# One layer block: mixed token mixers, cross-attention, feed-forward, convolution and MLP

A Trainium2 kernel in Tile, and a series of changes to it. Each change is traced through the code, then its result is given.

The kernel keeps 256 tokens feature-major in `H` and passes them through token mixers, gated branches, cross-attention, a feed-forward block, a convolution block and a final MLP. `Stream.sub` loads each weight block of `unit` and `unit_tok` by DMA from the sync queue, and ScalarE and VectorE split it into a high and a low `F32R` part. `unit` and `unit_tok` accumulate high-high, high-low and low-high products in PSUM `main` tiles, which occupy one bank each up to the cross-attention and two banks each from the feed-forward block on. VectorE, ScalarE and GpSimd scale, activate and sum the results, while the generator `gemv` is advanced by `tick` to compute the modulation vector `mod` in between. Slots of tagged pools and the dependencies traced between instructions order writers and readers.

## The inputs

The reference program's inputs, by name, type and shape:

~~~text
x: float32 [1, 256, 2048]
mem: float32 [1, 256, 2048]
norm_mix: float32 [1, 2048]
w_in: float32 [1, 2048, 12560]
dn_conv: float32 [1, 4, 3072]
dn_a_log: float32 [1, 8]
dn_dt_bias: float32 [1, 8]
dn_norm: float32 [1, 128]
swa_sinks: float32 [1, 8]
w_br_dn: float32 [1, 1024, 2048]
w_br_swa: float32 [1, 512, 2048]
w_br_sb: float32 [1, 512, 2048]
w_o: float32 [1, 2048, 2048]
norm_xattn: float32 [1, 2048]
norm_mem: float32 [1, 2048]
w_xq: float32 [1, 2048, 512]
w_xkv: float32 [1, 2048, 1024]
w_xo: float32 [1, 512, 2048]
norm_ffn: float32 [1, 2048]
w_up: float32 [1, 2048, 8192]
ffn_conv: float32 [1, 3, 8192]
w_down: float32 [1, 4096, 2048]
norm_final: float32 [2048]
c_2: float32 [1, 2048]
norm1_g_2: float32 [1, 2048]
norm2_g_2: float32 [1, 2048]
mod_w_2: float32 [1, 2048, 12288]
mod_b_2: float32 [1, 12288]
mlp_w1_2: float32 [1, 2048, 8192]
mlp_w2_2: float32 [1, 8192, 2048]
conv_w_in_2: float32 [1, 2048, 4096]
conv_b_in_2: float32 [1, 4096]
conv_dw_w_2: float32 [1, 31, 2048]
conv_dw_b_2: float32 [1, 2048]
conv_ln_g_2: float32 [1, 2048]
conv_ln_b_2: float32 [1, 2048]
conv_w_out_2: float32 [1, 2048, 2048]
conv_b_out_2: float32 [1, 2048]
moba_w_qkv_2: float32 [0, 2048, 6144]
moba_q_g_2: float32 [0, 128]
moba_k_g_2: float32 [0, 128]
moba_w_o_2: float32 [0, 2048, 2048]
fox_w_in_2: float32 [0, 2048, 8208]
fox_b_f_2: float32 [0, 16]
fox_q_g_2: float32 [0, 128]
fox_k_g_2: float32 [0, 128]
fox_w_o_2: float32 [0, 2048, 2048]
~~~

## The kernel

This version passes the check below. Parts that the changes do not touch are left out, as marked.

~~~python
import math
from contextlib import ExitStack
import numpy as np
import concourse.bass as bass
import concourse.tile as tile
from concourse import mybir
F32 = mybir.dt.float32
F32R = mybir.dt.float32r
AF = mybir.ActivationFunctionType
ALU = mybir.AluOpType
AX = mybir.AxisListType
PSUM = bass.MemoryType.PSUM
D = 2048
T = 256
EPS = 1e-6
SWA_ORDER = [0, 4, 1, 5, 2, 6, 3, 7]
PAR = {}
_at = 0
for _n, _c in [
    ("nxat", 16), ("nmem", 16), ("nffn", 16), ("nfin", 16), ("dnconv", 96), ("dnnorm", 1),
    ("ffnconv", 192), ("n1", 16), ("n2", 16), ("b_in", 32), ("dww", 496), ("dwb", 16), ("lng", 16),
    ("lnb", 16), ("bout", 16), ("modb", 96), ("c", 16), ("alog", 8), ("dtb", 8), ("sinks", 8),
]:
    PAR[_n] = (_at, _c)
    _at += _c
NPAR = _at
CST = {}
_at = 0
for _n, _c in [("ident", 128), ("ones", 128), ("k", 8), ("fold", 32)]:
    CST[_n] = (_at, _c)
    _at += _c
NCST = _at
CS1 = {}
_at = 0
for _n, _c in [
    ("tri", 128), ("m0", 128), ("lvl", 640), ("causal", 128), ("dist0", 128), ("dist1", 256), ("negm", 384), ("rtri", 128),
]:
    CS1[_n] = (_at, _c)
    _at += _c
NCS1 = _at
def shape_constants():
    a = np.zeros((128, NCST), np.float32)
    b = np.zeros((128, NCS1), np.float32)
    def put(arr, table, name, val):
        o, c = table[name]
        arr[:, o : o + c] = np.asarray(val, np.float32).reshape(128, c)
    p = np.arange(128)
    put(a, CST, "ident", np.eye(128))
    put(a, CST, "ones", np.ones((128, 128)))
    k = np.zeros((128, 8))
    k[:, 0] = EPS
    k[:, 1] = -0.5 * math.log(128.0)
    k[:, 2] = math.log(0.5)
    put(a, CST, "k", k)
    put(a, CST, "fold", np.tile(np.eye(32), (4, 1)))
    r, c = p[:, None], p[None, :]
    put(b, CS1, "tri", r <= c)
    put(b, CS1, "m0", (r // 2 == c // 2) & (r > c))
    lvl = np.zeros((128, 5, 128))
    for l in range(5):
        s = 1 << l
        lvl[:, l] = (r // (2 * s) == c // (2 * s)) & ((r // s) % 2 == 0) & ((c // s) % 2 == 1)
    put(b, CS1, "lvl", lvl)
    put(b, CS1, "causal", (c >= r) * 128.0 ** -0.5)
    big = 1e30
    q = p[:, None]
    d0 = q - p[None, :]
    put(b, CS1, "dist0", np.where(d0 >= 0, d0, big))
    d1 = q + 128 - np.arange(256)[None, :]
    put(b, CS1, "dist1", np.where((d1 >= 0) & (d1 < 128), d1, big))
    diag = np.where(p[:, None] < p[None, :], 0.0, -big)
    put(b, CS1, "negm", np.concatenate([diag, np.zeros((128, 128)), diag], 1))
    put(b, CS1, "rtri", p[:, None] >= p[None, :])
    return a, b
def build(tc, I, out, dbg=None, stop=None):
    nc = tc.nc
    V, A, G, PE, SY = nc.vector, nc.scalar, nc.gpsimd, nc.tensor, nc.sync
    MUL, ADD, SUB, MAX, MIN = ALU.mult, ALU.add, ALU.subtract, ALU.max, ALU.min
    dbg = dbg or {}
    root = ExitStack()
    def open_pool(name, bufs=1, space=None, stack=root, reuse=True):
        kw = dict(name=name, bufs=bufs)
        if space is not None:
            kw["space"] = space
        elif reuse:
            kw["reuse_waits"] = "tile"
        return stack.enter_context(tc.tile_pool(**kw))
    def dump(name, ap):
        if name in dbg:
            SY.dma_start(dbg[name], ap)
    def f(ap):
        return ap.bitcast(F32)
    def bc(ap, n):
        return ap.unsqueeze(1).to_broadcast([ap.shape[0], n, ap.shape[1]])
    def bcl(ap, n):
        return ap.unsqueeze(2).to_broadcast([ap.shape[0], ap.shape[1], n])
# ... lines 97 to 101 left out
    par = cp.tile([128, NPAR], F32, name="par")
    cst = cp.tile([128, NCST], F32, name="cst")
    def P(name, i=0, n=1):
        o = PAR[name][0] + i
        return par[:, o : o + n]
    def C0(name):
        o, c = CST[name]
        return cst[:, o : o + c]
    ident, ones = C0("ident"), C0("ones")
    ones_r = cp.tile([128, 128], F32R, name="ones_r")
    K_EPS, K_LNS, K_LNH = (C0("k")[:, i : i + 1] for i in range(3))
    XA = cp.tile([128, 2, 16, 258], F32R, name="XA")
    H = cp.tile([128, 16, 256], F32, name="H")
    def rstd_tile(name):
        return cp.tile([128, 256], F32, name=name, tag="rstd", bufs=2)
    def side(name, shape=(128, 512)):
        return pp.tile(list(shape), F32, name=name, tag="side", bufs=3)
    def main(name):
        return pmain.tile([128, 2, 256], F32, name=name, tag="main", bufs=3)
    def att(name):
        return pmain.tile([128, 512], F32, name=name, tag="att", bufs=2)
    class Stream:
        def __init__(self):
            self.n, self.early, self.then = 0, {}, {}
        def ahead(self, ap):
            self.early[self.key(ap)] = self.sub(ap)
        def key(self, ap):
            return ap.tensor.name, ap.offset
        def sub(self, ap):
            if self.key(ap) in self.early:
                return self.early.pop(self.key(ap))
            i = self.n
            self.n += 1
            raw = ring.tile([128, 4, 256], F32, name=f"raw{i}", tag="raw", bufs=RAW)
            self.load = SY.dma_start(raw.rearrange("p a b -> p (a b)"), ap)
            hi = ring.tile([128, 4, 256], F32R, name=f"whi{i}", tag="whi", bufs=HI)
            lo = ring.tile([128, 4, 256], F32R, name=f"wlo{i}", tag="wlo", bufs=LO)
            A.copy(hi, raw)
            V.tensor_tensor(lo, raw, f(hi), op=SUB)
            self.then.pop(i, lambda: None)()
            return hi, lo
    RAW, HI, LO = 4, 3, 3
    W = Stream()
    def unit(ps, w, subs, X, kt0=0, n=256, wide=True):
        one = ps.shape[2] <= 256
        if wide and not one:
            for si, s in enumerate(subs):
                hi, lo = W.sub(w[s])
                for q in range(4):
                    kt = kt0 + si * 4 + q
                    both = X(slice(0, 2), kt)[:, :, :256]
                    for j in range(2):
                        wh, wl = hi[:, q, j * 128 : j * 128 + 128], lo[:, q, j * 128 : j * 128 + 128]
                        PE.matmul(ps[:, j].rearrange("p (a b) -> p a b", a=2), wh, both, start=si == 0 and q == 0, stop=False)
                        PE.matmul(ps[:, j, :256], wl, both[:, 0], start=False, stop=si == len(subs) - 1 and q == 3)
            U = W.spare(f"wide{W.n}")
            A.copy(U, ps[:, :, 256:])
            V.tensor_tensor(ps[:, :, :256], ps[:, :, :256], U, op=ADD)
            return
        for si, s in enumerate(subs):
            hi, lo = W.sub(w[s])
            for q in range(4):
                kt = kt0 + si * 4 + q
                st = si == 0 and q == 0
                sp = si == len(subs) - 1 and q == 3
                xh, xl = X(0, kt)[:, :n], X(1, kt)[:, :n]
                for j in range(2):
                    wh, wl = hi[:, q, j * 128 : j * 128 + 128], lo[:, q, j * 128 : j * 128 + 128]
                    PE.matmul(ps[:, j, :n], wh, xh, start=st and not (one and j), stop=False)
                    PE.matmul(ps[:, j, :n], wh, xl, start=False, stop=False)
                    PE.matmul(ps[:, j, :n], wl, xh, start=False, stop=sp and (j == 1 or not one))
    def unit_tok(ps, w, subs, X):
        for si, s in enumerate(subs):
            hi, lo = W.sub(w[s])
            for q in range(4):
                kt = si * 4 + q
                st, sp = kt == 0, kt == len(subs) * 4 - 1
                for t in range(2):
                    xh, xl = (X(i, kt)[:, t * 128 : t * 128 + 128] for i in range(2))
                    PE.matmul(ps[:, t, :256], xh, hi[:, q], start=st and t == 0, stop=False)
                    PE.matmul(ps[:, t, :256], xh, lo[:, q], start=False, stop=False)
                    PE.matmul(ps[:, t, :256], xl, hi[:, q], start=False, stop=sp and t == 1)
    def of(t):
        return lambda i, kt: t[:, i, kt, :]
    def split_scaled(dst, kt, src, g):
        A.activation(dst[:, 0, kt, :256], src, AF.Copy, scale=g)
        V.scalar_tensor_tensor(dst[:, 1, kt, :256], src, g, f(dst[:, 0, kt, :256]), op0=MUL, op1=SUB)
    class Stats:
        def __init__(self, pool, name, tag="sacc", sqtag="ssq", engine=None, bufs=2):
            self.pool, self.name, self.n, self.sqtag, self.engine = pool, name, 0, sqtag, engine
            self.bufs = bufs
            self.acc = pool.tile([128, 2, 256], F32, name=name + "_acc", tag=tag, bufs=1)
        def add(self, src, scale=None, add=None):
            if self.n == 0:
                sq = self.acc
            else:
                sq = self.pool.tile([128, 2, 256], F32, name=f"{self.name}_sq{self.n}", tag=self.sqtag, bufs=self.bufs)
            if self.engine is not None:
                self.engine.tensor_tensor(sq, src, src, op=MUL)
            elif scale is None:
                A.activation(sq, src, AF.Square)
            else:
                for j in range(2):
                    A.activation(sq[:, j], src[:, j], AF.Square, scale=scale[j])
            if self.n:
                (add or G).tensor_tensor(self.acc, self.acc, sq, op=ADD)
            self.n += 1
        def total(self, whole=False):
            ps = side(self.name + "_ps")
            if whole:
                for j in range(2):
                    PE.matmul(ps[:, :256], ones, self.acc[:, j], start=j == 0, stop=j == 1)
                return ps[:, :256]
            hi = self.pool.tile([128, 2, 256], F32R, name=self.name + "_hi", tag=self.sqtag, bufs=self.bufs)
            lo = self.pool.tile([128, 2, 256], F32R, name=self.name + "_lo", tag=self.sqtag, bufs=self.bufs)
            A.copy(hi, self.acc)
            V.tensor_tensor(lo, self.acc, f(hi), op=SUB)
            for i in range(4):
                PE.matmul(ps[:, :256], ones_r, (hi, lo)[i // 2][:, i % 2], start=i == 0, stop=i == 3)
            return ps[:, :256]
        def token_columns(self, dst):
            ps = side(self.name + "_pc")
            for t in range(2):
                for j in range(2):
                    PE.matmul(ps[:, t : t + 1], self.acc[:, j, t * 128 : t * 128 + 128], ones[:, :1], start=j == 0, stop=j == 1)
            self.rsqrt(dst, ps[:, :2], 1.0 / D)
        def rsqrt(self, dst, src, scale):
            A.activation(dst, src, AF.Ln, bias=K_EPS, scale=scale)
            A.activation(dst, dst, AF.Exp, scale=-0.5)
        def rstd(self, dst):
            self.rsqrt(dst, self.total(), 1.0 / D)
            return dst
# ... lines 234 to 236 left out
    cs1 = p1b.tile([128, NCS1], F32, name="cs1")
    nmix = p1.tile([128, 16], F32, name="nmix")
    def C1(name):
        o, c = CS1[name]
        return cs1[:, o : o + c]
# ... lines 242 to 246 left out
    rxt = p1.tile([128, 2], F32, name="rxt")
    def load_x(i):
        hb = H[:, 2 * i : 2 * i + 2, :]
        SY.dma_start(hb, I["xT"][:, 2 * i : 2 * i + 2, :])
        for kt in (2 * i, 2 * i + 1):
            split_scaled(XA, kt, H[:, kt, :], nmix[:, kt : kt + 1])
    def rest():
        load_x(7)
        W.ahead(wi[17][0])
        with tc.issue_after(W.load.ins):
            SY.dma_start(cst, I["cst"])
            A.copy(ones_r, ones)
            SY.dma_start(par, I["par"])
        for i in range(8):
            stx.add(H[:, 2 * i : 2 * i + 2, :])
        stx.rstd(rx)
        stx.token_columns(rxt)
# ... lines 264 to 269 left out
    Y = H
    def scaled(dst, ps, r):
        V.tensor_tensor(dst, ps[:, :, :256], bc(r, 2), op=MUL)
    def log_exp_next():
        tc.keep_in_program_order(A.preload_act_table_set("natural_log_exp_and_others"))
    def sigmoid_into(dst, x):
        A.activation(dst, x, AF.Exp, scale=-1.0)
        V.tensor_scalar(dst, dst, 3e38, None, op0=MIN)
        A.activation(dst, dst, AF.Ln, bias=1.0)
        A.activation(dst, dst, AF.Exp, scale=-1.0)
    def silu_into(dst, x, y, name):
        e = p1.tile([128, 2, 256], F32, name=name + "_e", tag="sil", bufs=3)
        sigmoid_into(e, x)
        V.tensor_tensor(dst, x, e, op=MUL)
    def dn_unit(u, blocks, dst, name):
        ps = main(name)
        unit(ps, wi[u], range(4), XAf)
        U = p1.tile([128, 2, 259], F32, name=name + "_u", tag="cu", bufs=2)
        G.memset(U[:, :, 0:3], 0.0)
        scaled(U[:, :, 3:259], ps, rx)
        acc = p1.tile([128, 2, 256], F32, name=name + "_a", tag="ca", bufs=2)
        more = p1.tile([128, 2, 256], F32, name=name + "_m", tag="sil", bufs=3)
# ... lines 292 to 298 left out
        silu_into(dst, acc, None, name)
    def column_sums(ps, src, hi, lo):
        A.copy(hi, src)
        G.tensor_tensor(lo, src, f(hi), op=SUB)
        PE.matmul(ps, ones_r, hi, start=True, stop=False)
        PE.matmul(ps, ones_r, lo, start=False, stop=True)
    def unit_length(q, name):
        flat = q.rearrange("p w c -> p (w c)")
        sq = p1.tile([128, 512], F32, name=name + "_s", tag="sil", bufs=3)
        hi = p1.tile([128, 512], F32R, name=name + "_h", tag="sil", bufs=3)
        lo = p1.tile([128, 512], F32R, name=name + "_l", tag="ca", bufs=2)
        G.tensor_tensor(sq, flat, flat, op=MUL)
        ps = side(name)
        column_sums(ps, sq, hi, lo)
        rs = p1.tile([128, 512], F32, name=name + "_r", tag="sil", bufs=3)
        A.activation(rs, ps, AF.Ln, bias=K_EPS)
        A.activation(rs, rs, AF.Exp, scale=-0.5)
        V.tensor_tensor(flat, flat, rs, op=MUL)
    def dn_project(gr, fill=iter(())):
        qk = p1.tile([128, 4, 2, 256], F32, name=f"qk{gr}", tag="qk", bufs=2)
        v = p1.tile([128, 4, 256], F32, name=f"v{gr}", tag="v", bufs=2)
# ... lines 320 to 331 left out
    def dn_core(gr, qk, v):
        n_ = f"g{gr}"
        hs = slice(4 * gr, 4 * gr + 4)
        def tmp(name, shape, tag, bufs=1, dtype=F32):
            return p1.tile(list(shape), dtype, name=name + n_, tag=tag, bufs=bufs)
        GB = []
# ... lines 338 to 348 left out
        E = tmp("E", (128, 2, 4, 128), "E")
        ET = tmp("ET", (128, 2, 4, 128), "ET")
# ... lines 351 to 387 left out
        X = tmp("X", (128, 8, 128), "X")
        VV = tmp("VV", (128, 8, 128), "VV")
# ... lines 390 to 422 left out
            def tiles(name):
                return [side(f"{name}{c}{o.start}{n_}")[o].rearrange("p (m c) -> p m c", m=512 // c)[:, :8] for o in ups]
# ... lines 425 to 446 left out
        S = tmp("S", (128, 4, 128), "kbg")
# ... lines 448 to 471 left out
    def dn_finish(gr, v):
        n_ = f"f{gr}"
        hs = slice(4 * gr, 4 * gr + 4)
        def tmp(name, shape, tag, dtype=F32):
            return p1.tile(list(shape), dtype, name=name + n_, tag=tag)
# ... lines 477 to 489 left out
    def z_units():
        for i in range(4):
            ps = main(f"z{i}")
            unit(ps, wi[12 + i], range(4), XAf)
            U = p1.tile([128, 2, 256], F32, name=f"z{i}_u", tag="ca", bufs=2)
            scaled(U, ps, rx)
            silu_into(Y[:, 2 * i : 2 * i + 2], U, None, f"z{i}")
    sixw = p1b.tile([128, 6, 256], F32, name="swa6", tag="six", bufs=2)
# ... lines 498 to 507 left out
    def swa_attention():
        six = sixw
        vtok = p1b.tile([128, 2, 128], F32, name="swavt")
# ... lines 511 to 514 left out
        for t in range(2):
            nk = 128 * (t + 1)
            dist = C1(f"dist{t}")
            for u in range(2):
                n_ = f"{t}{u}"
                pu = slice(64 * u, 64 * u + 64)
                s = p1b.tile([128, 4, 256], F32, name="s" + n_, tag="sw", bufs=3)
# ... lines 522 to 529 left out
                mx = p1b.tile([128, 4, 4], F32, name="mx" + n_, tag="mx", bufs=2)
# ... lines 531 to 542 left out
                pT = p1b.tile([128, 2, 4, 128], F32, name="pT" + n_, tag="sw", bufs=3)
# ... lines 544 to 554 left out
    def sb_units(hh):
        six = p1b.tile([128, 6, 256], F32, name=f"sb6{hh}", tag="six", bufs=2)
        for i in range(2):
            ps = main(f"sbqk{hh}{i}")
            unit(ps, wi[19 + 2 * hh + i], range(4), XAf)
            scaled(six[:, 2 * i : 2 * i + 2], ps, rx)
        ps = main(f"sbv{hh}")
        unit_tok(ps, wi[23 + hh], range(4), XAf)
        for t in range(2):
            A.activation(six[:, 4 + t], ps[:, t, :256], AF.Copy, scale=rxt[:, t : t + 1])
        return six
    def sb_attention(hh):
        six = sb_units(hh)
        for i in range(2):
# ... lines 569 to 573 left out
            zt = p1b.tile([128, 2, 384], F32, name="zt" + n_, tag="sw", bufs=3)
# ... lines 575 to 592 left out
    def weave(*chains):
        chains = list(chains)
        while chains:
            chains = [c for c in chains if next(c, c) is not c]
    def chain(*parts):
        for p in parts:
            yield from p
# ... lines 600 to 608 left out
    abT = p1.tile([16, 256], F32, name="abT", tag="D1")
# ... lines 610 to 613 left out
    ab = p1.tile([128, 2, 16], F32, name="ab")
    V.tensor_copy(ab.rearrange("p a b -> p (a b)"), pat[:, :32])
    sm = p1.tile([128, 10, 16], F32, name="sm")
    def S16(i):
        return sm[:, i].rearrange("p (t h) -> p t h", t=2)
# ... lines 619 to 625 left out
    ea = p1.tile([128, 8], F32, name="ea")
# ... lines 627 to 654 left out
    if stop == "mix":
        sm1.close()
        root.close()
        return
    late = open_pool("late")
    def operand(name):
        stack = ExitStack()
        return open_pool(name, stack=stack).tile([128, 2, 16, 256], F32R, name=name), stack
    XC, sC = operand("XC")
    XB, sB = operand("XB")
    XBf, XCf = of(XB), of(XC)
    mod = late.tile([128, 96], F32, name="mod")
    cs = late.tile([128, 16], F32, name="cs")
    def ev(name):
        return late.tile([128, 2, 256], F32, name=name, tag="ev", bufs=7)
    W.spare = ev
    def gemv():
        sigmoid_into(cs, P("c", 0, 16))
        V.tensor_tensor(cs, cs, P("c", 0, 16), op=MUL)
        for gi in range(12):
            acc = [late.tile([128, 1024], F32, name=f"macc{gi}_{i}", tag=f"macc{i}") for i in range(2)]
            for kt in range(16):
                raw = late.tile([128, 1024], F32, name=f"mw{gi}_{kt}", tag="mw", bufs=3)
                SY.dma_start(raw, I["mod_w"][kt * 128 : kt * 128 + 128, gi * 1024 : gi * 1024 + 1024])
                ck = cs[:, kt : kt + 1]
                if kt == 0:
                    V.tensor_scalar(acc[0], raw, ck, None, op0=MUL)
                elif kt == 1:
                    A.activation(acc[1], raw, AF.Copy, scale=ck)
                elif kt % 2 == 0:
                    V.scalar_tensor_tensor(acc[0], raw, ck, acc[0], op0=MUL, op1=ADD)
                else:
                    A.activation(raw, raw, AF.Copy, scale=ck)
                    G.tensor_tensor(acc[1], acc[1], raw, op=ADD)
                if kt < 15:
                    yield
            G.tensor_tensor(acc[0], acc[0], acc[1], op=ADD)
            V.transpose(acc[1], acc[0])
            part = late.tile([128, 32], F32, name=f"mpart{gi}", tag="mpart", bufs=2)
            V.tensor_reduce(part, acc[1].rearrange("p (a b) -> p a b", b=32), axis=AX.X, op=ADD)
            ps = side(f"mod{gi}")
            for b in range(4):
                PE.matmul(ps[32 * b : 32 * b + 32, :8], C0("fold"), part[:, b : 32 : 4], start=True, stop=True)
            V.tensor_tensor(mod[:, gi * 8 : gi * 8 + 8], ps[:, :8], P("modb", gi * 8, 8), op=ADD)
            yield
    modulation = gemv()
    def tick(n):
        for _ in range(n):
            next(modulation, None)
    def split_plain(dst, src, scale=None):
        A.activation(dst(0), src, AF.Copy, scale=1.0 if scale is None else scale)
        if scale is None:
            V.tensor_tensor(dst(1), src, f(dst(0)), op=SUB)
        else:
            V.scalar_tensor_tensor(dst(1), src, scale, f(dst(0)), op0=MUL, op1=SUB)
    def blocks(t, lo, hi):
        return lambda i: t[:, i, lo:hi, :256]
    for i in range(4):
        split_plain(blocks(XC, 4 * i, 4 * i + 4), Y[:, 4 * i : 4 * i + 4])
    G.dma_start(H, I["xT"])
    def gates(n):
        th = []
        for i in range(3):
            ps = main(f"gate{n}_{i}")
            unit(ps, wi[25 + 3 * n + i], range(4), XAf)
            U = ev(f"gu{n}_{i}")
            scaled(U, ps, rx)
            if n < NEXP:
                sigmoid_into(U, U)
            else:
                A.activation(U, U, AF.Tanh, scale=0.5)
                if n == 7 and i == 2:
                    log_exp_next()
            th.append(U)
            if n:
                tick(2)
        return th
    NEXP = 2
    ahead = gates(0)
    for n in range(8):
        th = ahead
        if n < 7:
            ahead = gates(n + 1)
        for i, (subs, kt0) in enumerate((((0, 1), 0), ((2,), 8), ((3,), 12))):
            ps = main(f"br{n}_{i}")
            unit(ps, I["w_br"][n], subs, XCf, kt0)
            if n < NEXP:
                V.tensor_tensor(th[i], th[i], ps, op=MUL)
            else:
                V.scalar_tensor_tensor(th[i], th[i], 1.0, ps, op0=ADD, op1=MUL)
        G.tensor_tensor(th[0], th[0], th[1], op=ADD)
        G.tensor_tensor(th[0], th[0], th[2], op=ADD)
        split_plain(blocks(XB, 2 * n, 2 * n + 2), th[0], None if n < NEXP else 0.5)
        tick(2)
    def residual(ps, n, gains, gi, sums):
        hb = H[:, 2 * n : 2 * n + 2, :]
        V.tensor_tensor(hb, hb, ps[:, :, :256], op=ADD)
        sums(hb)
        for j in range(2):
            kt = 2 * n + j
            split_scaled(XA, kt, H[:, kt, :], gains[:, gi + kt : gi + kt + 1])
    st1 = Stats(late, "st1")
    for n in range(8):
        ps = main(f"wo{n}")
        unit(ps, I["w_o"][n], range(4), XBf)
        residual(ps, n, par, PAR["nxat"][0], st1.add)
        tick(2)
    dump("h1", H)
    if stop == "wo":
        sB.close()
        sC.close()
        sm1.close()
        root.close()
        return
    stm = Stats(late, "stm", "sacc2")
    for i in range(8):
        mt = ev(f"mem{i}")
        G.dma_start(mt, I["memT"][:, 2 * i : 2 * i + 2, :])
        for j in range(2):
            kt = 2 * i + j
            split_scaled(XC, kt, mt[:, j], P("nmem", kt))
        stm.add(mt)
    sB.close()
    sx = ExitStack()
    px = open_pool("px", stack=sx)
    rm = px.tile([128, 256], F32, name="rm")
    rmt = px.tile([128, 2], F32, name="rmt")
# ... lines 782 to 784 left out
    kT = px.tile([128, 4, 256], F32, name="xkT")
    xv = px.tile([128, 2, 512], F32, name="xv")
    xq = px.tile([128, 4, 256], F32, name="xq")
    xy = px.tile([128, 2, 4, 256], F32R, name="xy")
# ... lines 789 to 797 left out
    for t in range(2):
        p = px.tile([128, 4, 256], F32, name=f"xp{t}", tag="xp", bufs=2)
        mx = px.tile([128, 2, 4], F32, name=f"xmx{t}", tag="xmx", bufs=2)
# ... lines 801 to 820 left out
    for t in range(2):
        pT = px.tile([128, 2, 4, 128], F32, name=f"xpT{t}", tag="xpT")
        for kb in range(2):
            ps = side(f"xpt{t}{kb}")
            pr = ps.rearrange("p (h i) -> p h i", h=4)
            for h in range(4):
                PE.transpose(pr[:, h], pts[t][:, h, kb * 128 : kb * 128 + 128], ident)
            V.tensor_copy(pT[:, kb], pr)
        ps = side(f"xo{t}")
        pr = ps.rearrange("p (h i) -> p h i", h=4)
        for h in range(4):
            for kb in range(2):
                PE.matmul(pr[:, h], xv[:, kb, h * 128 : h * 128 + 128], pT[:, kb, h], start=kb == 0, stop=kb == 1)
        A.copy(xy[:, 0, :, t * 128 : t * 128 + 128], pr)
        V.tensor_tensor(xy[:, 1, :, t * 128 : t * 128 + 128], pr, f(xy[:, 0, :, t * 128 : t * 128 + 128]), op=SUB)
    st2 = Stats(late, "st2")
    for n in range(8):
        ps = main(f"wxo{n}")
        unit(ps, I["w_xo"][n], [0], of(xy))
        residual(ps, n, par, PAR["nffn"][0], st2.add)
    sx.close()
    dump("h2", H)
    if stop == "xo":
        sC.close()
        sm1.close()
        root.close()
        return
    sm1.close()
    pmain2 = open_pool("pmain2", space=PSUM)
    def main(name):
        return pmain2.tile([128, 2, 512], F32, name=name, tag="main", bufs=2)
    XB, sB = operand("XB2")
    sf = ExitStack()
    pf = open_pool("pf", stack=sf)
    r2 = st2.rstd(rstd_tile("r2"))
    def hid(i, kt):
        return XB[:, i, kt, :] if kt < 16 else XC[:, i, kt - 16, :]
    for n in range(32):
        ps = main(f"up{n}")
        unit(ps, I["w_up"][n], range(4), XAf)
        U = pf.tile([128, 2, 258], F32, name=f"fu{n}", tag="fu", bufs=2)
        G.memset(U[:, :, 0:2], 0.0)
        scaled(U[:, :, 2:258], ps, r2)
        acc = ev(f"fa{n}")
        for j in range(2):
            w = 3 * (32 * j + n)
            A.activation(acc[:, j], U[:, j, 0:256], AF.Copy, scale=P("ffnconv", w))
            for k in range(1, 3):
                V.scalar_tensor_tensor(acc[:, j], U[:, j, k : k + 256], P("ffnconv", w + k), acc[:, j], op0=MUL, op1=ADD)
        A.activation(acc[:, 0], acc[:, 0], AF.Silu)
        if n == 31:
            log_exp_next()
        V.tensor_tensor(acc[:, 0], acc[:, 0], acc[:, 1], op=MUL)
        split_plain(lambda i: hid(i, n), acc[:, 0])
        tick(2)
    sf.close()
    ge = late.tile([128, 4, 16], F32, name="ge")
    g1e, g2e, og, bo = (ge[:, i] for i in range(4))
    V.tensor_tensor(g1e, P("nfin", 0, 16), P("n1", 0, 16), op=MUL)
    V.scalar_tensor_tensor(g1e, mod[:, 16:32], 1.0, g1e, op0=ADD, op1=MUL)
    st3 = Stats(late, "st3")
    st4 = Stats(late, "st4", "sacc2")
    for n in range(8):
        ps = main(f"dn{n}")
        unit(ps, I["w_down"][n], range(8), hid, wide=n < 7)
        def sums(hb):
            last = V if n == 7 else G
            st4.add(hb, [P("nfin", 2 * n + j) for j in range(2)], last)
            st3.add(hb, None, last)
        residual(ps, n, g1e, 0, sums)
        tick(8)
    sB.close()
    sC.close()
    dump("h3", H)
    dump("mod", mod)
    if stop == "ffn":
        root.close()
        return
    def put_shift(sh):
        A.copy(XA[:, 0, :, 256], sh)
        V.tensor_tensor(XA[:, 1, :, 256], sh, f(XA[:, 0, :, 256]), op=SUB)
    G.memset(f(XA[:, :, :, 257]), 0.0)
    put_shift(mod[:, 0:16])
    XB, sB = operand("XB3")
    XBf = of(XB)
    sv = ExitStack()
    pv = open_pool("pv", stack=sv)
    VO = pv.tile([128, 16, 2, 129], F32, name="VO")
    G.memset(VO[:, :, :, 128], 1.0)
    def half(ap):
        return ap.rearrange("p (t c) -> p t c", t=2)
    rr = None
    def vt(name, tag, n=2, bufs=2):
        return pv.tile([128, n, 256], F32, name=name, tag=tag, bufs=bufs)
    r3 = rstd_tile("r3")
    ra = pv.tile([128, 256], F32, name="ra")
    la = pv.tile([128, 4, 256], F32, name="la")
    npiv, piv, sd, nmr = (la[:, i] for i in range(4))
    LNP = 4
    t3, t4 = st3.total(True), st4.total(True)
    st3.rsqrt(r3, t3, 1.0 / D)
    V.tensor_scalar(ra, t3, EPS / D, EPS * EPS, op0=MUL, op1=ADD)
    V.scalar_tensor_tensor(ra, t4, 1.0 / D, ra, op0=MUL, op1=ADD)
    A.activation(ra, ra, AF.Ln)
    A.activation(ra, ra, AF.Exp, scale=-0.5)
    tc.keep_in_program_order(A.preload_act_table_set("sigmoid_and_others"))
    pln, gram = side("pln")[:, :256], side("gram")[:, :258].rearrange("p (t c) -> p t c", t=2)
    for n in range(16):
        ps = main(f"ci{n}")
        unit(ps, I["cw_in"][n], range(4), XAf, n=258, wide=False)
        bcol = pv.tile([128, 2], F32, name=f"cb{n}", tag="cb", bufs=2)
        o = PAR["b_in"][0] + n
        V.tensor_tensor(bcol, ps[:, :, 256], par[:, o : o + 17 : 16], op=ADD)
        U = vt(f"cu{n}", "cu")
        scaled(U, ps, ra)
        A.activation(U[:, 1], U[:, 1], AF.Sigmoid, bias=bcol[:, 1:2])
        if n == 15:
            log_exp_next()
        Q = pv.tile([128, 286], F32, name=f"cq{n}", tag="cq", bufs=2)
        G.memset(Q[:, 0:30], 0.0)
        V.scalar_tensor_tensor(Q[:, 30:286], U[:, 0], bcol[:, 0:1], U[:, 1], op0=ADD, op1=MUL)
        o, w = VO[:, n, :, :128], PAR["dww"][0] + 31 * n
        NP, NE = (16, 1) if n < 13 else ((14, 4), (9, 9), (6, 14))[n - 13]
        pa = vt(f"pa{n}", "pa", 1)[:, 0]
        A.activation(pa, Q[:, 0:256], AF.Identity, scale=par[:, w : w + 1], bias=P("dwb", n))
        for k in range(1, NP):
            pt = vt(f"pt{n}_{k}", "pt", 1, 3)[:, 0]
            A.activation(pt, Q[:, k : k + 256], AF.Copy, scale=par[:, w + k : w + k + 1])
            G.tensor_tensor(pa, pa, pt, op=ADD)
        if NE:
            pe = side(f"pe{n}")[:, :256]
            for k in range(31 - NE, 31):
                dg = pv.tile([128, 128], F32, name=f"dg{n}_{k}", tag="dg", bufs=8)
                A.activation(dg, ident, AF.Copy, scale=par[:, w + k : w + k + 1])
                PE.matmul(pe, dg, Q[:, k : k + 256], start=k == 31 - NE, stop=k == 30)
        for k in range(NP, 31 - NE):
            qk, wk = half(Q[:, k : k + 256]), par[:, w + k : w + k + 1]
            if k > NP:
                V.scalar_tensor_tensor(o, qk, wk, o, op0=MUL, op1=ADD)
            elif n < LNP:
                V.tensor_scalar(o, qk, wk, None, op0=MUL)
            else:
                V.scalar_tensor_tensor(o, qk, wk, half(npiv), op0=MUL, op1=ADD)
        if NE:
            V.tensor_tensor(pa, pa, pe, op=ADD)
        (V if NE else G).tensor_tensor(o, o, half(pa), op=ADD)
        todo = [n]
        if n < LNP:
# ... lines 969 to 980 left out
    with tc.manual_schedule(engines={mybir.EngineType.DVE, mybir.EngineType.Activation, mybir.EngineType.Pool}):
# ... lines 982 to 992 left out
        for i in range(9):
            if i < 8:
# ... lines 995 to 998 left out
                for b in (2 * i, 2 * i + 1):
                    A.activation(VO[:, b, :, :128], VO[:, b, :, :128], AF.Silu, scale=P("lng", b), bias=P("lnb", b))
                A.copy(XB[:, 0, 2 * i : 2 * i + 2].rearrange("p b (t c) -> p b t c", t=2), o)
            if i:
                ln_end = V.tensor_tensor(*(x.rearrange("p b (t c) -> p b t c", t=2) for x in (XB[:, 1, 2 * i - 2 : 2 * i],)), VO[:, 2 * i - 2 : 2 * i, :, :128], f(XB[:, 0, 2 * i - 2 : 2 * i]).rearrange("p b (t c) -> p b t c", t=2), op=SUB)
        A.preload_act_table_set("natural_log_exp_and_others")
    V.tensor_scalar(og, mod[:, 32:48], 1.0, None, op0=ADD)
    V.tensor_tensor(bo, og, P("bout", 0, 16), op=MUL)
    V.scalar_tensor_tensor(g2e, mod[:, 64:80], 1.0, P("n2", 0, 16), op0=ADD, op1=MUL)
    put_shift(mod[:, 48:64])
    st5 = Stats(late, "st5")
    before = ln_end
    for n in range(8):
        ps = main(f"co{n}")
        unit(ps, I["cw_out"][n], range(4), XBf, wide=n > 1)
        U = ev(f"cy{n}")
        for j in range(2):
            kt = 2 * n + j
            A.activation(U[:, j], ps[:, j, :256], AF.Identity, scale=og[:, kt : kt + 1], bias=bo[:, kt : kt + 1])
        hb = H[:, 2 * n : 2 * n + 2, :]
        with tc.issue_after(before.ins):
            for kt in (2 * n, 2 * n + 1):
                V.scalar_tensor_tensor(H[:, kt], H[:, kt], P("nfin", kt), r3, op0=MUL, op1=MUL)
        before = V.tensor_tensor(hb, hb, U, op=ADD)
        for j in range(2):
            kt = 2 * n + j
            split_scaled(XA, kt, H[:, kt, :], g2e[:, kt : kt + 1])
        st5.add(hb)
        tick(2)
    sv.close()
    dump("h4", H)
    if stop == "conv":
        sB.close()
        root.close()
        return
    XC, sC = operand("XC2")
    sm_ = ExitStack()
    pm = open_pool("pm", stack=sm_)
    r5 = st5.rstd(rstd_tile("r5"))
    for half in range(2):
        for n in range(16):
            ps = main(f"m1_{half}_{n}")
            unit(ps, I["w1"][16 * half + n], range(4), XAf, n=258, wide=False)
            bcol = pm.tile([128, 2], F32, name=f"mb{half}_{n}", tag="mb", bufs=2)
            for j in range(2):
                V.tensor_copy(bcol[:, j : j + 1], ps[:, j, 256:257])
            U = ev(f"mu{half}_{n}")
            scaled(U, ps, r5)
            for j in range(2):
                A.activation(U[:, j], U[:, j], AF.Relu, bias=bcol[:, j : j + 1])
            A.activation(U, U, AF.Square)
            dst = XB if n < 8 else XC
            split_plain(blocks(dst, 2 * (n % 8), 2 * (n % 8) + 2), U)
            tick(2)
        if half == 0:
            V.tensor_scalar(og, mod[:, 80:96], 1.0, None, op0=ADD)
        for n in range(8):
            ps = main(f"m2_{half}_{n}")
            unit(ps, I["w2"][n], range(8 * half, 8 * half + 8), hid, wide=n < 7 or not half)
            for j in range(2):
                kt = 2 * n + j
                V.scalar_tensor_tensor(H[:, kt], ps[:, j, :256], og[:, kt : kt + 1], H[:, kt], op0=MUL, op1=ADD)
            if half:
                SY.dma_start(out[:, 2 * n : 2 * n + 2, :], H[:, 2 * n : 2 * n + 2, :])
    sm_.close()
    sC.close()
    sB.close()
    root.close()
def pack(inp):
    g = {k: np.asarray(v) for k, v in inp.items()}
    def units(w, nsub=None):
        k, n = w.shape
        w = w.reshape(k // 512, 4, 128, n // 256, 256).transpose(3, 0, 2, 1, 4)
        return np.ascontiguousarray(w).reshape(n // 256, k // 512, 128, 1024)
    def fm(v):
        v = v.reshape(v.shape[:-1] + (-1, 128))
        return np.moveaxis(v, (-1, -2), (0, 1))
# ... lines 1076 to 1131 left out
def kernel(**inputs):
    import concourse.bacc as bacc
    from concourse.bass_utils import run_bass_kernel_spmd
    nc = bacc.Bacc("TRN2", target_bir_lowering=False, num_devices=1)
    arrays = pack(inputs)
    I = {k: nc.dram_tensor(k, v.shape, F32, kind="ExternalInput").ap() for k, v in arrays.items()}
    out = nc.dram_tensor("out", (128, 16, 256), F32, kind="ExternalOutput").ap()
    with tile.TileContext(nc, schedule_with_timeline_sim=True) as tc:
        build(tc, I, out)
    r = run_bass_kernel_spmd(nc, [arrays], core_ids=[0])
    got = np.asarray(r.results[0]["out"])
    return np.ascontiguousarray(got.transpose(2, 1, 0).reshape(1, 256, 2048))
~~~

## The check

Each version is built for the chip and then run in the instruction-level simulator with its race detector on. The run must end, and the outputs must be finite and agree with the reference within bounds. A version can fail by a data race (a PSUM bank conflict among them), a semaphore race, a deadlock, NaN or inf, wrong values, a read of memory that it has not written, or a refusal by the build. The simulator fills memory that was never written with NaN and refuses most reads of bytes that still belong to an earlier tile. Tile gives a tile its slot at its first write; tiles of one tag take their slots in the order in which the code first writes them, while other ready work may be reordered; a deadlock over slots is found when the kernel is built.

## Change 1, to the kernel above

~~~diff
--- before.py
+++ after.py
@@ -171,6 +171,7 @@
                     PE.matmul(ps[:, j, :n], wh, xl, start=False, stop=False)
                     PE.matmul(ps[:, j, :n], wl, xh, start=False, stop=sp and (j == 1 or not one))
     def unit_tok(ps, w, subs, X):
+        one = ps.shape[2] <= 256
         for si, s in enumerate(subs):
             hi, lo = W.sub(w[s])
             for q in range(4):
@@ -178,9 +179,9 @@
                 st, sp = kt == 0, kt == len(subs) * 4 - 1
                 for t in range(2):
                     xh, xl = (X(i, kt)[:, t * 128 : t * 128 + 128] for i in range(2))
-                    PE.matmul(ps[:, t, :256], xh, hi[:, q], start=st and t == 0, stop=False)
+                    PE.matmul(ps[:, t, :256], xh, hi[:, q], start=st and not (one and t), stop=False)
                     PE.matmul(ps[:, t, :256], xh, lo[:, q], start=False, stop=False)
-                    PE.matmul(ps[:, t, :256], xl, hi[:, q], start=False, stop=sp and t == 1)
+                    PE.matmul(ps[:, t, :256], xl, hi[:, q], start=False, stop=sp and (t == 1 or not one))
     def of(t):
         return lambda i, kt: t[:, i, kt, :]
     def split_scaled(dst, kt, src, g):
@@ -191,7 +192,7 @@
             self.pool, self.name, self.n, self.sqtag, self.engine = pool, name, 0, sqtag, engine
             self.bufs = bufs
             self.acc = pool.tile([128, 2, 256], F32, name=name + "_acc", tag=tag, bufs=1)
-        def add(self, src, scale=None, add=None):
+        def add(self, src, scale=None):
             if self.n == 0:
                 sq = self.acc
             else:
@@ -204,14 +205,10 @@
                 for j in range(2):
                     A.activation(sq[:, j], src[:, j], AF.Square, scale=scale[j])
             if self.n:
-                (add or G).tensor_tensor(self.acc, self.acc, sq, op=ADD)
+                G.tensor_tensor(self.acc, self.acc, sq, op=ADD)
             self.n += 1
-        def total(self, whole=False):
+        def total(self):
             ps = side(self.name + "_ps")
-            if whole:
-                for j in range(2):
-                    PE.matmul(ps[:, :256], ones, self.acc[:, j], start=j == 0, stop=j == 1)
-                return ps[:, :256]
             hi = self.pool.tile([128, 2, 256], F32R, name=self.name + "_hi", tag=self.sqtag, bufs=self.bufs)
             lo = self.pool.tile([128, 2, 256], F32R, name=self.name + "_lo", tag=self.sqtag, bufs=self.bufs)
             A.copy(hi, self.acc)
@@ -730,6 +727,10 @@
                 tick(2)
         return th
     NEXP = 2
+    sm1.close()
+    pmain2 = open_pool("pmain2", space=PSUM)
+    def main(name):
+        return pmain2.tile([128, 2, 512], F32, name=name, tag="main", bufs=2)
     ahead = gates(0)
     for n in range(8):
         th = ahead
@@ -739,31 +740,30 @@
             ps = main(f"br{n}_{i}")
             unit(ps, I["w_br"][n], subs, XCf, kt0)
             if n < NEXP:
-                V.tensor_tensor(th[i], th[i], ps, op=MUL)
+                V.tensor_tensor(th[i], th[i], ps[:, :, :256], op=MUL)
             else:
-                V.scalar_tensor_tensor(th[i], th[i], 1.0, ps, op0=ADD, op1=MUL)
+                V.scalar_tensor_tensor(th[i], th[i], 1.0, ps[:, :, :256], op0=ADD, op1=MUL)
         G.tensor_tensor(th[0], th[0], th[1], op=ADD)
         G.tensor_tensor(th[0], th[0], th[2], op=ADD)
         split_plain(blocks(XB, 2 * n, 2 * n + 2), th[0], None if n < NEXP else 0.5)
         tick(2)
-    def residual(ps, n, gains, gi, sums):
+    def residual(ps, n, gains, gi, stats):
         hb = H[:, 2 * n : 2 * n + 2, :]
         V.tensor_tensor(hb, hb, ps[:, :, :256], op=ADD)
-        sums(hb)
         for j in range(2):
             kt = 2 * n + j
             split_scaled(XA, kt, H[:, kt, :], gains[:, gi + kt : gi + kt + 1])
+        stats.add(hb)
     st1 = Stats(late, "st1")
     for n in range(8):
         ps = main(f"wo{n}")
         unit(ps, I["w_o"][n], range(4), XBf)
-        residual(ps, n, par, PAR["nxat"][0], st1.add)
+        residual(ps, n, par, PAR["nxat"][0], st1)
         tick(2)
     dump("h1", H)
     if stop == "wo":
         sB.close()
         sC.close()
-        sm1.close()
         root.close()
         return
     stm = Stats(late, "stm", "sacc2")
@@ -837,18 +837,13 @@
     for n in range(8):
         ps = main(f"wxo{n}")
         unit(ps, I["w_xo"][n], [0], of(xy))
-        residual(ps, n, par, PAR["nffn"][0], st2.add)
+        residual(ps, n, par, PAR["nffn"][0], st2)
     sx.close()
     dump("h2", H)
     if stop == "xo":
         sC.close()
-        sm1.close()
         root.close()
         return
-    sm1.close()
-    pmain2 = open_pool("pmain2", space=PSUM)
-    def main(name):
-        return pmain2.tile([128, 2, 512], F32, name=name, tag="main", bufs=2)
     XB, sB = operand("XB2")
     sf = ExitStack()
     pf = open_pool("pf", stack=sf)
@@ -882,12 +877,9 @@
     st4 = Stats(late, "st4", "sacc2")
     for n in range(8):
         ps = main(f"dn{n}")
-        unit(ps, I["w_down"][n], range(8), hid, wide=n < 7)
-        def sums(hb):
-            last = V if n == 7 else G
-            st4.add(hb, [P("nfin", 2 * n + j) for j in range(2)], last)
-            st3.add(hb, None, last)
-        residual(ps, n, g1e, 0, sums)
+        unit(ps, I["w_down"][n], range(8), hid)
+        residual(ps, n, g1e, 0, st3)
+        st4.add(H[:, 2 * n : 2 * n + 2, :], [P("nfin", 2 * n + j) for j in range(2)])
         tick(8)
     sB.close()
     sC.close()
@@ -917,13 +909,13 @@
     la = pv.tile([128, 4, 256], F32, name="la")
     npiv, piv, sd, nmr = (la[:, i] for i in range(4))
     LNP = 4
-    t3, t4 = st3.total(True), st4.total(True)
-    st3.rsqrt(r3, t3, 1.0 / D)
-    V.tensor_scalar(ra, t3, EPS / D, EPS * EPS, op0=MUL, op1=ADD)
-    V.scalar_tensor_tensor(ra, t4, 1.0 / D, ra, op0=MUL, op1=ADD)
-    A.activation(ra, ra, AF.Ln)
+    st3.rstd(r3)
+    t4 = st4.total()
+    V.tensor_tensor(ra, r3, r3, op=MUL)
+    V.scalar_tensor_tensor(ra, t4, 1.0 / D, ra, op0=MUL, op1=MUL)
+    A.activation(ra, ra, AF.Ln, bias=K_EPS)
     A.activation(ra, ra, AF.Exp, scale=-0.5)
-    tc.keep_in_program_order(A.preload_act_table_set("sigmoid_and_others"))
+    V.tensor_tensor(ra, ra, r3, op=MUL)
     pln, gram = side("pln")[:, :256], side("gram")[:, :258].rearrange("p (t c) -> p t c", t=2)
     for n in range(16):
         ps = main(f"ci{n}")
~~~

The change opens the two-bank `pmain2` pool before the gates, so the branch, output and cross-attention products take `unit`'s wide path, adapts `unit_tok`, and simplifies the `Stats` sums and `ra`. Two things are to be checked: whether the seven `ev` slots suffice for `th`, `ahead` and the wide path's spare tile, and whether `unit_tok`'s start flags open each PSUM bank it accumulates in.

`ev` serves tiles of one tag with `bufs=7`. In iteration `n`, `th` holds three of them and `gates(n + 1)` fills three more for `ahead`. Each `unit` call on the wide path writes its spare with `A.copy(U, ps[:, :, 256:])`, and its one reader is `V.tensor_tensor(ps[:, :, :256], ps[:, :, :256], U, op=ADD)`. The branch loop is fullest: three, three and one make seven. The next spare takes the slot which that addition frees, and the addition waits for no later tile. The tiles of the next `gates` call take the slots of the old `th`, whose last readers stand earlier in the code, so the slots suffice.

A `pmain` tile has `ps.shape[2]` of 256, so both halves share a 2 KiB bank and `one` is true. Only `t == 0` starts. The Trainium skill's page "PSUM — Partial Sum Buffer" states that a start clears the written-bits of the whole bank, so the first matmul of `t == 1` overwrites. A `pmain2` tile has 512 columns per half, one bank each. There `one` is false, and `start=st and not (one and t)` starts both halves at `kt == 0`. After `sm1.close()`, two such tiles and three `side` tiles take seven of eight banks.

Verdict: it passes the check.

Result: the version passed the check.

## Change 2, on top of change 1

~~~diff
--- before.py
+++ after.py
@@ -1030,7 +1030,7 @@
     for half in range(2):
         for n in range(16):
             ps = main(f"m1_{half}_{n}")
-            unit(ps, I["w1"][16 * half + n], range(4), XAf, n=258, wide=False)
+            unit(ps, I["w1"][16 * half + n], range(4), XAf, n=258)
             bcol = pm.tile([128, 2], F32, name=f"mb{half}_{n}", tag="mb", bufs=2)
             for j in range(2):
                 V.tensor_copy(bcol[:, j : j + 1], ps[:, j, 256:257])
@@ -1046,7 +1046,7 @@
             V.tensor_scalar(og, mod[:, 80:96], 1.0, None, op0=ADD)
         for n in range(8):
             ps = main(f"m2_{half}_{n}")
-            unit(ps, I["w2"][n], range(8 * half, 8 * half + 8), hid, wide=n < 7 or not half)
+            unit(ps, I["w2"][n], range(8 * half, 8 * half + 8), hid)
             for j in range(2):
                 kt = 2 * n + j
                 V.scalar_tensor_tensor(H[:, kt], ps[:, j, :256], og[:, kt : kt + 1], H[:, kt], op0=MUL, op1=ADD)
~~~

The change drops the `wide` arguments from the two `unit` calls of the final MLP, so both take the default path for two-bank `main` tiles. Two things are to be checked: whether column 256 of `ps` holds the shift's product when `bcol` copies it, and whether the `ev` slots suffice for the spare tile in both loops.

`put_shift(mod[:, 48:64])` writes the shift into column 256 of `XA`, its high part at index 0 and its low part at index 1. The `main` tiles are `[128, 2, 512]` here, so `one` is false, and `wide` is now true. The call enters the first branch of `unit`, which never reads `n`. There `both = X(slice(0, 2), kt)[:, :, :256]` cuts column 256 off.

The matmul of `wh` with `both` fills 512 columns of `ps[:, j]`: 0 to 255 from the high part, 256 to 511 from the low part. The closing addition rewrites only `ps[:, :, :256]`. So `ps[:, j, 256:257]`, which becomes `bcol`, is the low-part product of token 0, a rounding remainder instead of the shift's product.

The `ev` slots hold: a trip of the first loop uses a spare and `U`, the second loop one spare, against seven. Everything runs, but `AF.Relu, bias=bcol[:, j : j + 1]` gives all 256 tokens the wrong bias, and the shift is missing from the MLP.

Verdict: it gives wrong values.

Result: the version gave wrong values.

~~~text
output 0 (1, 256, 2048): relative error 9.811e-02 (under 2e-2 is asked for); farthest at (0, 88, 1558): 1.5924310684204102 for -8.229305267333984
~~~

## Change 3, on top of change 1

~~~diff
--- before.py
+++ after.py
@@ -179,9 +179,9 @@
                 st, sp = kt == 0, kt == len(subs) * 4 - 1
                 for t in range(2):
                     xh, xl = (X(i, kt)[:, t * 128 : t * 128 + 128] for i in range(2))
-                    PE.matmul(ps[:, t, :256], xh, hi[:, q], start=st and not (one and t), stop=False)
+                    PE.matmul(ps[:, t, :256], xh, hi[:, q], start=st and t == 0, stop=False)
                     PE.matmul(ps[:, t, :256], xh, lo[:, q], start=False, stop=False)
-                    PE.matmul(ps[:, t, :256], xl, hi[:, q], start=False, stop=sp and (t == 1 or not one))
+                    PE.matmul(ps[:, t, :256], xl, hi[:, q], start=False, stop=sp and t == 1)
     def of(t):
         return lambda i, kt: t[:, i, kt, :]
     def split_scaled(dst, kt, src, g):
~~~

The change makes `unit_tok` set `start` only on the first matmul of `t == 0` and `stop` only on the last of `t == 1`, whatever the width of `ps`. Two things are to be checked: whether the `t == 1` half of a 512-wide `main` tile begins from cleared written-bits, and whether both halves of a 256-wide tile in `sb_units` keep their partial sums.

From the `def main(name)` before `ahead = gates(0)` on, a `main` tile is `[128, 2, 512]` F32: each half fills a 2 KiB bank, and there are two slots. In the cross-attention, `xv[:, kb, h * 128 : h * 128 + 128]` is contracted over memory tokens, so its values come with tokens on partitions, the layout that `unit_tok` produces in such a tile. By then both slots have held tiles written by `unit`'s `ps[:, j]` matmuls, which set the written-bits of all 512 columns in both banks.

The Trainium skill's page "PSUM — Partial Sum Buffer" states that a start clears only the bank of its output. `start=st and t == 0` therefore clears the first bank alone. The first matmul of `t == 1` has `start=False`, meets set bits, and adds to bytes that belong to the earlier tile.

In `sb_units` the tile is `[128, 2, 256]`, one bank: the single start clears both halves, and `t == 1` overwrites first. That place holds. For `xv`, the accumulation reads another tile's data, and a chip would sum onto stale values.

Verdict: it reads memory that it has not written, or goes out of bounds.

Result: the version read memory that it had not written, or went out of bounds.

~~~text
RuntimeError: Attempt to read data for psum tensor xv0_9467 (id: 243) accessed memory that's potentially conflicting with
  - xq0_9245 (line 733, 
~~~

## Change 4, on top of change 1

~~~diff
--- before.py
+++ after.py
@@ -171,7 +171,6 @@
                     PE.matmul(ps[:, j, :n], wh, xl, start=False, stop=False)
                     PE.matmul(ps[:, j, :n], wl, xh, start=False, stop=sp and (j == 1 or not one))
     def unit_tok(ps, w, subs, X):
-        one = ps.shape[2] <= 256
         for si, s in enumerate(subs):
             hi, lo = W.sub(w[s])
             for q in range(4):
@@ -179,9 +178,9 @@
                 st, sp = kt == 0, kt == len(subs) * 4 - 1
                 for t in range(2):
                     xh, xl = (X(i, kt)[:, t * 128 : t * 128 + 128] for i in range(2))
-                    PE.matmul(ps[:, t, :256], xh, hi[:, q], start=st and not (one and t), stop=False)
+                    PE.matmul(ps[:, t, :256], xh, hi[:, q], start=st and t == 0, stop=False)
                     PE.matmul(ps[:, t, :256], xh, lo[:, q], start=False, stop=False)
-                    PE.matmul(ps[:, t, :256], xl, hi[:, q], start=False, stop=sp and (t == 1 or not one))
+                    PE.matmul(ps[:, t, :256], xl, hi[:, q], start=False, stop=sp and t == 1)
     def of(t):
         return lambda i, kt: t[:, i, kt, :]
     def split_scaled(dst, kt, src, g):
@@ -727,10 +726,6 @@
                 tick(2)
         return th
     NEXP = 2
-    sm1.close()
-    pmain2 = open_pool("pmain2", space=PSUM)
-    def main(name):
-        return pmain2.tile([128, 2, 512], F32, name=name, tag="main", bufs=2)
     ahead = gates(0)
     for n in range(8):
         th = ahead
@@ -740,9 +735,9 @@
             ps = main(f"br{n}_{i}")
             unit(ps, I["w_br"][n], subs, XCf, kt0)
             if n < NEXP:
-                V.tensor_tensor(th[i], th[i], ps[:, :, :256], op=MUL)
+                V.tensor_tensor(th[i], th[i], ps, op=MUL)
             else:
-                V.scalar_tensor_tensor(th[i], th[i], 1.0, ps[:, :, :256], op0=ADD, op1=MUL)
+                V.scalar_tensor_tensor(th[i], th[i], 1.0, ps, op0=ADD, op1=MUL)
         G.tensor_tensor(th[0], th[0], th[1], op=ADD)
         G.tensor_tensor(th[0], th[0], th[2], op=ADD)
         split_plain(blocks(XB, 2 * n, 2 * n + 2), th[0], None if n < NEXP else 0.5)
@@ -764,6 +759,7 @@
     if stop == "wo":
         sB.close()
         sC.close()
+        sm1.close()
         root.close()
         return
     stm = Stats(late, "stm", "sacc2")
@@ -842,8 +838,13 @@
     dump("h2", H)
     if stop == "xo":
         sC.close()
+        sm1.close()
         root.close()
         return
+    sm1.close()
+    pmain2 = open_pool("pmain2", space=PSUM)
+    def main(name):
+        return pmain2.tile([128, 2, 512], F32, name=name, tag="main", bufs=2)
     XB, sB = operand("XB2")
     sf = ExitStack()
     pf = open_pool("pf", stack=sf)
~~~

The change moves the `pmain2` opening back behind the cross-attention, restores `unit_tok`'s single start and stop, and lets the branch products read all of `ps`. Two things are to be checked: whether every `unit_tok` call receives a `main` tile whose two halves share one bank, and whether `ps` in the `br` loop has the shape of `th[i]` and is written throughout.

`main` is looked up when its caller runs. Up to the `def main(name)` behind `if stop == "xo":` it returns a `pmain` tile, `[128, 2, 256]` F32, which is 2 KiB per partition and one bank. `sb_units` and the cross-attention stand before that line, so their two halves share a bank. At `kt == 0` the matmul of `t == 0` starts and clears the bits of all 512 columns. The first matmul of `t == 1` meets clear bits and overwrites, and every later one adds. One start per tile is enough.

In the `br` loop, `th[i]` comes from `ev` as `[128, 2, 256]`, the shape of `ps`. Since `one` is true, `unit` skips the wide branch and writes `ps[:, j, :n]` with `n` of 256 for `j` 0 and 1, all 512 columns. `start=st and not (one and j)` opens the bank once per call, also for `(2,)` and `(3,)`, where `si == 0` on their only block. The products with `ps` thus read equal shapes and no unwritten column, with `ps` as the only PSUM input.

Verdict: it passes the check.

Result: the version passed the check.
